# A change to a kernel

A Trainium2 kernel in Tile. Each change is traced through the code before it is run; then its result is given, and at the end why.

## The inputs

From the reference program:

~~~python
D_MODEL = 1024
BATCH = 1
SEQ = 4096
DEPTH = 1
DEC_BATCH = 8
DEC_SEQ = 4
PAST_LEN = 16384
PAGE_SIZE = 128
N_GROUPS = 4
GROUP_W = D_MODEL // N_GROUPS
MIX_W = N_GROUPS * GROUP_W
N_IN_BLOCKS = 12
IN_W = N_IN_BLOCKS * GROUP_W
SSM_CH = 16
SSM_GROUPS = GROUP_W // SSM_CH
SSM_STATE = 64
CONV_K = 3
HEAD_DIM = 64
SB_HEADS = GROUP_W // HEAD_DIM
SB_BIAS_INIT = -6.0
MEM_HEADS = 4
MEM_HEAD_DIM = GROUP_W // MEM_HEADS
N_MEM = 256
Q_BLOCK = 128
EPS = 1e-6
DT_MIN = 1e-3
DT_MAX = 1e-1
kernel_name = "hymba_s5_conv_stickbreak_mem_step"
~~~

The reference program's inputs, by name, type and shape:

~~~text
x_prompt: float32 [1, 4096, 1024]
x_sample: float32 [8, 4, 1024]
cache_sb_k: float32 [1280, 1, 128, 4, 64]
cache_sb_v: float32 [1280, 1, 128, 4, 64]
state_ssm_re: float32 [8, 1, 16, 64]
state_ssm_im: float32 [8, 1, 16, 64]
state_conv: float32 [8, 1, 2, 256]
cache_mem_k: float32 [8, 1, 256, 4, 64]
cache_mem_v: float32 [8, 1, 256, 4, 64]
page_table: int32 [8, 128]
mem_prompt: float32 [1, 256, 1024]
norm_g: float32 [1, 1024]
w_in: float32 [1, 1024, 3072]
w_out: float32 [1, 1024, 1024]
group_norm_g: float32 [1, 4, 256]
ssm_lambda_re: float32 [1, 16, 64]
ssm_lambda_im: float32 [1, 16, 64]
ssm_b_re: float32 [1, 16, 64, 16]
ssm_b_im: float32 [1, 16, 64, 16]
ssm_c_re: float32 [1, 16, 16, 64]
ssm_c_im: float32 [1, 16, 16, 64]
ssm_log_dt: float32 [1, 16]
ssm_d: float32 [1, 256]
ssm_w_glu: float32 [1, 256, 256]
conv_w: float32 [1, 3, 256]
sb_bias: float32 [1, 4]
w_mem_kv: float32 [1, 1024, 512]
final_norm_g: float32 [1024]
~~~

## The kernel

This version passes the check below. Parts that the changes do not touch are left out, as marked.

~~~python
import math
from contextlib import ExitStack
import concourse.bass as bass
import concourse.tile as tile
from concourse import mybir
from concourse._compat import with_exitstack
# ... lines 7 to 12 stand in the diff
PSUM = bass.MemoryType.PSUM
DRAM = bass.MemoryType.DRAM
SEQ, DM, GW = 4096, 1024, 256
KT = DM // 128
CH = 512
NCH = SEQ // CH
EPS = 1e-6
A_U, A_G, B_B, B_C, B_X, B_G, C_Q, C_K, C_V, C_G, M_Q, M_G = range(12)
def dap(ap, off, dims):
    return bass.AP(tensor=ap.tensor, offset=ap.offset + off, ap=dims)
@with_exitstack
def hymba_kernel(ctx: ExitStack, tc: tile.TileContext, x_p, x_s, cache_k, cache_v, s_re, s_im, s_conv,
# ... lines 25 to 31 left out
    mm, tr = nc.tensor.matmul, nc.tensor.transpose
    V, S, P, SP = nc.vector, nc.scalar, nc.gpsimd, nc.sync
    def act(out, in_, f=AF.Copy, **kw):
        return S.activation(out, in_, f, **kw)
    def tt(eng, out, a, b, op):
        return eng.tensor_tensor(out=out, in0=a, in1=b, op=op)
    cst = ctx.enter_context(tc.tile_pool(name="cst", bufs=1))
    dram = ctx.enter_context(tc.tile_pool(name="dram", bufs=1, space=DRAM))
    qscr = dram.tile([2, GW, SEQ], F32, name="qscr")
    kscr = dram.tile([2, GW, SEQ], F32, name="kscr")
    vscr = dram.tile([8, 2, 128, 4, 128], F32, name="vscr")
    gscr = dram.tile([GW, SEQ], F32, name="gscr")
    ascr = dram.tile([GW, SEQ], F32, name="ascr")
    mscr = [dram.tile([4, 128, 8, 128], F32, name=f"mscr{i}") for i in range(8)]
    hscr = dram.tile([32, 12 * GW], F32, name="hscr")
    yscr = dram.tile([8, 4, GW], F32, name="yscr")
    cscr = dram.tile([8, 6, GW], F32, name="cscr")
    PW = 5 * 128 + 2 * 129
    pack_d = dram.tile([128, 16, PW], F32, name="pack_d")
    ident = cst.tile([128, 128], F32, name="ident")
# ... lines 52 to 58 left out
    b4 = cst.tile([128, 4], F32, name="b4")
    nb4 = cst.tile([128, 4], F32, name="nb4")
# ... lines 61 to 64 left out
    def small_loads():
        SP.dma_start(b4, dap(sb_bias, 0, [[0, 128], [1, 4]]))
# ... lines 67 to 69 left out
    def biases():
        V.tensor_scalar(nb4, b4, -1.0, None, op0=ALU.mult)
        for h in range(4):
            V.tensor_copy(bdc[32 * h:32 * h + 32, 0:1], b4[32 * h:32 * h + 32, h:h + 1])
        V.tensor_scalar(bdc[:, 1:2], bdc[:, 0:1], -1.0, None, op0=ALU.mult)
    ycs = cst.tile([32, GW], F32, name="ycs")
    carry = cst.tile([128, 16], F32, name="carry")
    V.memset(carry, 0.0)
    bg = []
    def finish(g):
        for _ in g:
            pass
        if g in bg:
            bg.remove(g)
    def run_bg(skip=None):
        for g in list(bg):
            if g is not skip and next(g, "end") == "end":
                bg.remove(g)
    p1 = ExitStack()
    sb = p1.enter_context(tc.tile_pool(name="sb1", bufs=1))
    sx = ctx.enter_context(tc.tile_pool(name="sx", bufs=1, side="right"))
    ps = p1.enter_context(tc.tile_pool(name="ps1", bufs=1, space=PSUM))
    def ev(dt=F32, name="ev"):
        return sb.tile([128, 512], dt, tag="ev", name=name, bufs=5)
    def m4(name, shape=(128, 2, 512)):
        return sb.tile(list(shape), F32, tag="m4", name=name, bufs=5)
    def m8(name, shape=(128, 2, 1024)):
        return sb.tile(list(shape), F32, tag="m8", name=name, bufs=1)
    def trp(name="trp"):
        return ps.tile([128, 4, 128], F32, tag="tr", name=name, bufs=2)
    def msp(name="msp"):
        return ps.tile([128, 512], F32, tag="ms", name=name, bufs=2)
    ngr = sb.tile([128, DM], F32, name="ngr")
    wgl = cst.tile([128, 2, GW], F32, name="wgl")
    def consts():
        jp = ev(I32)[:, 0:128]
        P.iota(jp, pattern=[[1, 128]], base=0, channel_multiplier=-1)
        V.tensor_scalar(ident, jp, 0.0, None, op0=ALU.is_equal)
        t1 = ev()[:, 0:128]
        V.tensor_scalar(jmat, jp, 64.0, None, op0=ALU.is_equal)
# ... lines 110 to 115 left out
        tt(V, sel, ident[:, 0:33:32], ident[:, 64:97:32], ALU.add)
    def masks():
        pi = ev(I32)[:, 0:2]
        P.iota(pi[:, 0:1], pattern=[[0, 1]], base=0, channel_multiplier=1)
        pf = ev()[:, 0:5]
        pi, pj = pi[:, 0:1], pi[:, 1:2]
        V.tensor_scalar(pj, pi, 15, 2, op0=ALU.bitwise_and, op1=ALU.logical_shift_right)
        V.tensor_copy(pf[:, 0:1], pj)
        V.tensor_scalar(pj, pi, 5, None, op0=ALU.logical_shift_right)
        V.tensor_copy(pf[:, 1:2], pj)
        V.tensor_scalar(pj, pi, 3, None, op0=ALU.bitwise_and)
        V.tensor_copy(pf[:, 2:3], pj)
        V.tensor_scalar(pj, pi, 16, None, op0=ALU.bitwise_and)
# ... lines 129 to 136 left out
    def x_stats(x, n=128, then=lambda f: f()):
        ss = sb.tile([128, 4], F32, tag="ss", name="ss", bufs=4)
        for k in range(2):
            act(ev()[0:n], x[0:n, k * 512:(k + 1) * 512], AF.Square, accum_out=ss[0:n, k:k + 1])
        tt(V, ss[0:n, 0:1], ss[0:n, 0:1], ss[0:n, 1:2], ALU.add)
        V.tensor_scalar(ss[0:n, 0:1], ss[0:n, 0:1], 1.0 / DM, EPS, op0=ALU.mult, op1=ALU.add)
        tt(P, ss[0:n, 2:3], ss[0:n, 0:1], nhalf[0:n, 0:1], ALU.pow)
        then(lambda: V.scalar_tensor_tensor(x[0:n], x[0:n], ss[0:n, 2:3], ngr[0:n], op0=ALU.mult, op1=ALU.mult))
    xq = {}
    def x_tile(name="xt", dt=F32):
        return sx.tile([128, DM], dt, tag="xt", name=name, bufs=4)
# ... lines 148 to 150 left out
    def x_split(i, k4):
# ... lines 152 to 154 left out
        for k in range(4):
            tr(t[:, k, :], xs[:, (k4 * 4 + k) * 128:(k4 * 4 + k + 1) * 128], ident)
        hi = xh[:, k4 * 4:k4 * 4 + 4, 0, t0:t0 + 128]
        act(hi, t)
        tt(V, xh[:, k4 * 4:k4 * 4 + 4, 1, t0:t0 + 128], t, hi.bitcast(F32), ALU.subtract)
    def w_load(col):
        stg = sb.tile([128, KT, 128], F32, tag="stg", name="stg", bufs=2)
        SP.dma_start(stg, w_in[col // 128])
        return stg
    def w_split(stg, eng):
        whl = sb.tile([128, 2, KT, 128], F32R, tag="whl", name="whl", bufs=2)
        act(whl[:, 0], stg)
        lows.append(lambda: tt(eng, whl[:, 1], stg, whl[:, 0].bitcast(F32), ALU.subtract))
        return whl[:, 0], whl[:, 1]
    def proj(w, xh, o, t0, t1, between):
        hi, lo = w
        n = 4 if t1 - t0 > 256 else 2
        b = 4 - n
        for k in range(KT):
            mm(o[:, t0:t1], hi[:, k, :], xh[:, k, 0, t0:t1], start=(k == 0), stop=False)
            mm(o[:, t0:t1], hi[:, k, :], xh[:, k, 1, t0:t1], start=False, stop=False)
            mm(o[:, t0:t1], lo[:, k, :], xh[:, k, 0, t0:t1], start=False, stop=(k == KT - 1))
            if (k + 1) % (KT // n) == 0 and k + 1 < KT:
# ... lines 178 to 181 left out
    xsT = smpt[:, 0:256].rearrange("p (k n) -> p k n", k=KT)
    def sample_load():
        xt = x_tile()
        SP.dma_start(xt[0:32, :], x_s.rearrange("s t d -> (s t) d"))
        return xt
    def sample_x(xt):
        ti = ev(I32)[:, 0:128]
        P.iota(ti, pattern=[[0, 4], [1, 32]], base=128, channel_multiplier=-1)
        V.tensor_scalar(ti, ti, 31, None, op0=ALU.bitwise_and)
        V.tensor_scalar(rsum, ti, 0.0, None, op0=ALU.is_equal)
        x_stats(xt, 32)
    def sample_turn(xt):
        t = trp("xT")
        for k in range(KT):
            tr(t[:, k // 4, k % 4 * 32:k % 4 * 32 + 32], xt[0:32, k * 128:(k + 1) * 128], ident[0:32, 0:32])
        V.tensor_copy(smpt[:, 0:256], t[:, 0:2, :].rearrange("p a b -> p (a b)"))
    def sample_proj(stg, blk, ft):
        o = msp("sp")
        for k in range(KT):
            r = k % 4 * 32
            mm(o[r:r + 32, 0:128], xsT[:, k, :], stg[:, k, :], start=(k < 4), stop=(k >= 4))
        part = sb.tile([128, 128], F32, tag="ub", name="part", bufs=2)
        act(part, o[:, 0:128])
        soon.append(lambda: soon.append(lambda: soon.append(lambda: sample_sum(part, blk, ft))))
    def sample_sum(part, blk, ft):
        o = msp("ss")
        mm(o[:, 0:128], rsum, part, start=True, stop=True)
        if C_Q <= blk <= C_V:
            hq_done.append(blk)
            dst = hq[:, blk - C_Q, ft * 128:(ft + 1) * 128]
        else:
            dst = sb.tile([128, 128], F32, tag=f"r{ft + 1}", name="dst", bufs=1)
        act(dst, o[:, 0:128])
        if blk == C_Q:
            soon.append(lambda: dec_ready(ft))
        soon.append(lambda: SP.dma_start(hscr[:, blk * GW + ft * 128: blk * GW + ft * 128 + 128], dst[0:32]))
    def silu(o, then):
        sg = ev()
        act(sg, o, AF.Sigmoid)
# ... lines 221 to 230 left out
    def merge_gen(Y, b, c, sqs):
        so = msp("so")
# ... lines 233 to 255 left out
    def split_store(o, dst, ft, tok):
        hi = ev(F32R)
        act(hi, o)
        soon.append(lambda: split_rest(o, hi, dst, ft, tok))
    def split_rest(o, hi, dst, ft, tok):
        lo = ev(F32R)
# ... lines 262 to 264 left out
    def natural_gen(f, ft, tok, dsts):
# ... lines 266 to 271 left out
        for d in dsts:
            dst = vscr[tok // 512, ft] if d is None else \
# ... lines 274 to 279 left out
        return sb.tile(list(shape), F32, name=name)
# ... lines 281 to 297 left out
        V.tensor_scalar(out, out, 1.0, None, op0=ALU.add)
        ki = kis_
        V.tensor_scalar(k, k, 127.0, None, op0=ALU.add)
        V.tensor_copy(ki, k)
        V.tensor_scalar(ki, ki, 23, None, op0=ALU.logical_shift_left)
# ... lines 303 to 316 left out
    def ssm_setup():
# ... lines 318 to 320 left out
        def T(name, n=1):
            used[0] += n
            return pad[:, used[0] - n:used[0], :].rearrange("p a b -> p (a b)")
# ... lines 324 to 358 left out
        sn, sh, cs = T("sn"), T("sh"), T("cs")
        act(sn, r, AF.Sin)
        act(sh, r, AF.Sin, scale=0.5)
# ... lines 362 to 383 left out
        V.tensor_scalar(fhi, f8, 16384.0, None, op0=ALU.mult)
# ... lines 385 to 390 left out
        bri, bir, b1, b2, bu, x1, x2 = (big[:, q, :].rearrange("p (g c) -> p g c", g=16) for q in range(7))
        for dst, top, bot in ((bri, b_re, b_im), (bir, b_im, b_re)):
# ... lines 393 to 480 left out
        return sb.tile([128, PW], F32, tag="pkt", name=name, bufs=3)
    def rotations():
        it = ev()[:, 0:129]
        P.iota(it, pattern=[[1, 129]], base=0, channel_multiplier=0, allow_small_or_imprecise_dtypes=True)
# ... lines 485 to 505 left out
    def ssm_gen(ufs, sc):
# ... lines 507 to 523 left out
        for ft in range(2):
# ... lines 525 to 537 left out
            for k in range(9):
                if pend is not None:
                    pk_, ub_, pp, kk = pend
# ... lines 541 to 561 left out
                xt = trp("xx")
# ... lines 563 to 565 left out
                cs, sn = pkt[:, 640:769], pkt[:, 769:898]
# ... lines 567 to 591 left out
        hp = msp("hp")
# ... lines 593 to 663 left out
        for hp in range(2):
            for i in range(2):
                tr(t[:, 2 * hp + i, :], mk[:, 0, i, hp * 128:(hp + 1) * 128], ident)
        for hp in range(2):
# ... lines 668 to 670 left out
    def mem_gen(mq, Y, hp):
        pts, mxs = [], []
        def scale(t):
# ... lines 674 to 684 left out
        def score(t):
# ... lines 686 to 688 left out
            mx = sb.tile([128, 8], F32, tag="mx", name="mx", bufs=4)
# ... lines 690 to 692 left out
            for h in range(2):
                act(p[:, h, :], s2[:, h * 256:(h + 1) * 256], AF.Exp, scale=0.125, bias=mx[:, 2 + h:3 + h],
                    accum_out=mx[:, 4 + h:5 + h])
# ... lines 696 to 748 left out
    U_G = 2
    NU = 32 // U_G
# ... lines 751 to 760 left out
        P.iota(io, pattern=[[0, 1]], base=0, channel_multiplier=1)
        V.tensor_scalar(io, io, 31, None, op0=ALU.bitwise_and)
# ... lines 763 to 772 left out
        P.indirect_dma_start(out=kq[j], out_offset=None, in_=ck_rows,
                             in_offset=bass.IndirectOffsetOnAxis(ap=idxk[:, u // NU, gg:gg + 1], axis=0))
# ... lines 775 to 799 left out
        P.iota(ti, pattern=[[0, 32], [1, 4]], base=128, channel_multiplier=-1)
        V.tensor_scalar(ti, ti, 3, None, op0=ALU.bitwise_and)
        V.tensor_scalar(lq, ti, 0.0, None, op0=ALU.is_equal)
        for o_ in oms:
# ... lines 804 to 807 left out
        P.iota(ti, pattern=[[0, 4], [1, 32]], base=0, channel_multiplier=-1)
        perm_o = ev()[0:16, 0:128]
        V.tensor_scalar(perm_o, ti, 0.0, None, op0=ALU.is_equal)
        P.iota(ti, pattern=[[4, 4], [100, 2], [0, 4], [1, 4]], base=0, channel_multiplier=-1)
        V.tensor_scalar(pt2, ti, 0.0, None, op0=ALU.is_equal)
# ... lines 813 to 820 left out
    def dec_q(ft):
        qt = sb.tile([128, 128], F32, tag="qT", name="qt", bufs=1)
# ... lines 823 to 826 left out
    def dec_new():
        big = m4("new", (128, 1024))[0:32]
        used = [0]
        def T(name, w):
            used[0] += w
            return big[:, used[0] - w:used[0]]
        qT, kT = T("qT", 256), T("kT", 256)
# ... lines 834 to 842 left out
        bt, om, tx, mk, wt = T("bt", 128), T("om", 128), T("tx", 132), T("mk", 32), qT[:, 0:128]
# ... lines 844 to 849 left out
        P.affine_select(out=mk, in_=mk, pattern=[[-1, 32]], compare_op=ALU.is_gt, fill=0.0, base=0,
                        channel_multiplier=1)
        m3 = mk.rearrange("p (s t) -> p s t", s=8)
        P.affine_select(out=m3, in_=m3, pattern=[[4, 8], [0, 4]], compare_op=ALU.is_gt, fill=0.0, base=4,
                        channel_multiplier=-1)
# ... lines 855 to 877 left out
        P.affine_select(out=sm, in_=sm, pattern=[[-4, 8]], compare_op=ALU.is_ge, fill=0.0, base=0,
                        channel_multiplier=1)
        P.affine_select(out=sm, in_=sm, pattern=[[4, 8]], compare_op=ALU.is_gt, fill=0.0, base=4,
                        channel_multiplier=-1)
# ... lines 882 to 891 left out
    def dec_end(s, to, tend):
        ob = osb
# ... lines 894 to 898 left out
        V.tensor_scalar(t4, hmask, tend, None, op0=ALU.mult)
# ... lines 900 to 913 left out
    def decode():
        nu = 8 * NU
        n = U_G * nu
        W = U_G * 128
# ... lines 918 to 924 left out
                kts[j] = sb.tile([128, 1024], F32, tag="kT", name="kT", bufs=2)
# ... lines 926 to 934 left out
        to = wt = wT = None
        Ts = {}
        for j in range(n + 6):
# ... lines 938 to 940 left out
            if g == 0 and 1 <= u <= nu:
                c = u - 1
                om = oms[c % 2]
                T = Ts[c] = sb.tile([128, W + 1], F32, tag="dT", name="dT", bufs=3)
                V.tensor_tensor_scan(T[:, ::-1], om[:, ::-1], om[:, ::-1],
                                     1.0 if c % NU == 0 else Ts[c - 1][:, 0:1], op0=ALU.mult, op1=ALU.bypass)
                wt = sb.tile([128, W], F32, tag="dw", name="dw", bufs=2)
# ... lines 948 to 956 left out
            if g == 0 and 2 <= u <= nu + 1:
                c = u - 2
                s, w = divmod(c, NU)
                if w == 0:
                    to = ps.tile([128, GW], F32, tag="dO", name="dO", bufs=1)
# ... lines 962 to 968 left out
            if g == 1 and 1 <= u <= nu:
                for k in range(U_G):
                    tr(t[:, k, :], wt[:, k * 128:(k + 1) * 128], ident)
                wT = sb.tile([128, 4, U_G, 16], F32, tag="dwT", name="dwT", bufs=2)
# ... lines 973 to 976 left out
            if g == 1 and j < n:
                om = oms[u % 2]
                bt = sb.tile([128, W], F32, tag="dbt", name="dbt", bufs=1)
                act(om[:, 0:W].rearrange("p (g i x) -> p g x i", g=U_G, x=4), zv, AF.Sigmoid, scale=-0.125,
                    bias=bdc[:, 1:2])
                act(bt.rearrange("p (g i x) -> p g x i", g=U_G, x=4), zv, AF.Sigmoid, scale=0.125, bias=bdc[:, 0:1])
    qst_t, kst_t, vt_t = {}, {}, {}
# ... lines 984 to 986 left out
        qst_t[qc, hp] = t
    def load_keys(qc, hp, kb, t):
        SP.dma_start(t.bitcast(F32), kscr[:, hp * 128:(hp + 1) * 128, kb * 512:(kb + 1) * 512].rearrange("l p n -> p l n"))
        kst_t[qc, hp, kb] = t
    xh = sb.tile([128, KT, 2, 512], F32R, name="xh")
    dec = dict(gen=None, acc=0.0)
    def dec_step(k):
        dec["acc"] += k
        while dec["gen"] is not None and dec["acc"] >= 1.0:
            dec["acc"] -= 1.0
            if next(dec["gen"], "end") == "end":
                dec["gen"] = None
    RATE = 1.42
    sl_ = dict(k=0, now=[])
    fast = []
    def slot():
# ... lines 1003 to 1007 left out
        if k == 1:
            sl_["now"] = list(bg)
        for n, g in enumerate(sl_["now"]):
            if (n % 2 == k // 2 or g in fast) and g in bg and next(g, "end") == "end":
                bg.remove(g)
# ... lines 1013 to 1017 left out
    seq = [(c,) + x for c in range(NCH) for x in (order1 if 0 < c < NCH - 1 else order7 if c else order0)]
    stgs, whls, pjs, ufs = {}, {}, {}, {}
    st = {}
    def w_fetch(i):
        if i < len(seq):
            _, blk, ft = seq[i]
            stgs[i] = w_load(blk * GW + ft * 128)
# ... lines 1025 to 1027 left out
    def w_sample(i):
        stg = stgs.pop(i)
        if seq[i][0] == 0:
            sample_proj(stg, *seq[i][1:])
    jobs, lows, soon = [], [], []
    def x_job():
        if jobs:
            x_split(*jobs.pop(0))
    def catch_up():
        for _ in range(len(soon)):
            soon.pop(0)()
    def between(b):
        catch_up()
        if lows and b >= 1:
            lows.pop(0)()
        slot()
        x_job()
    def part(i, t0, t1):
        if i not in pjs:
            pjs[i] = ps.tile([128, 512], F32, tag="pj", name="pj", bufs=2)
        proj(whls[i], xh, pjs[i], t0, t1, between)
    hq_done = []
    def dec_ready(ft):
        dec_q(ft)
        if ft:
            dec["gen"] = decode()
    def post(i):
        c, blk, ft = seq[i]
        o = pjs.pop(i)
# ... lines 1057 to 1060 left out
        elif blk in (C_K, C_V):
# ... lines 1062 to 1065 left out
            bg.append(natural_gen(f, ft, tok, [o_k2] if blk == C_K else [o_v2, None]))
        elif blk == A_U:
# ... lines 1068 to 1070 left out
            if c % 2 and ft:
# ... lines 1072 to 1075 left out
                st["ssm"] = ssm_gen(dict(ufs), c // 2)
                bg.append(st["ssm"])
                if c == NCH - 1:
                    fast.append(st["ssm"])
        elif blk == M_Q:
            mq = sb.tile([128, 512], F32, tag="mq", name="mq", bufs=2)
            act(mq, o)
            if ft == 0:
# ... lines 1084 to 1088 left out
                bg.append(chain(st["mem"]))
            st["mem"].append(mem_gen(mq, st["Ym"], ft))
        elif blk == B_C:
            conv_c(o, ft, c)
        elif blk == B_X:
            conv_x(o, ft, c)
        elif blk == B_B:
# ... lines 1096 to 1098 left out
        elif blk in (B_G, M_G):
# ... lines 1100 to 1105 left out
            def gated(sl, sq=st["sq"]):
                sq[ft] = gate(Y[:, ft, :], sl, b, ft)
                if ft:
                    bg.append(merge_gen(Y, b, c, sq))
# ... lines 1110 to 1115 left out
    SP.dma_start(ngr, dap(norm_g, 0, [[0, 128], [1, DM]]))
# ... lines 1117 to 1124 left out
    lows.pop(0)()
# ... lines 1126 to 1138 left out
    bg.append(dec_consts())
# ... lines 1140 to 1144 left out
    def new_keys():
        while len(hq_done) < 6:
# ... lines 1147 to 1150 left out
    while i < len(seq):
        c, k = divmod(i, npc)
        if k in (0, npc - 2):
            for z in range(2):
                for j in range(2):
# ... lines 1156 to 1160 left out
                    if i == z == 0 and j == 1:
                        sample_turn(xst)
                        dec_index()
                        fast.append(first())
                        bg.extend(fast + [new_keys()])
# ... lines 1166 to 1172 left out
                    new = [4 * c + 2, 4 * c + 3] if (k, z, j) == (0, 0, 0) else \
                        [4 * c + 4, 4 * c + 5] if (k, z, j) == (npc - 2, 1, 0) and c + 1 < NCH else []
# ... lines 1175 to 1184 left out
        else:
# ... lines 1186 to 1188 left out
            if 14 <= k < 18 and c + 1 < NCH:
                x_load(4 * c - 10 + k)
            if 17 <= k < 21 and c + 1 < NCH:
                x_stats(xq[4 * c - 13 + k], then=soon.append)
            if c == NCH - 1 and k == 18:
                load_q(0, 0)
                load_keys(0, 0, 0, x_tile("k0", F32R).rearrange("p (l n) -> p l n", l=2))
            part(i, 0, 512)
            post(i)
            slot()
            i += 1
    catch_up()
    catch_up()
    while bg or dec["gen"] is not None:
        run_bg()
        dec_step(1.0)
# ... lines 1205 to 1311 stand in the diff
            act(sq, ya[0], AF.Square)
            sqs2.append(sq)
            if hp == 1:
                bg.append(merge_c(qc, y, list(sqs2)))
                sqs2.clear()
    sqs2 = []
    done_c = set()
    def merge_c(qc, y, sq):
        so = mtf("so")
        for ft in range(2):
            for hf in range(2):
                r = 64 * ft + 32 * hf
                mm(so[r:r + 32, 0:256], ones32, sq[ft][:, hf * 256:hf * 256 + 256], start=True, stop=True)
        ssb = ev2()[:, 0:256]
        act(ssb, so[:, 0:256])
        for ft in range(2):
            sl = ev2()
            SP.dma_start(sl, gscr[ft * 128:(ft + 1) * 128, qc * 512:(qc + 1) * 512])
            V.scalar_tensor_tensor(y[:, ft, :], y[:, ft, :], gnc[:, 4 + ft:5 + ft], sl, op0=ALU.mult, op1=ALU.mult)
        yield
        tp = mtf("rt")
# ... lines 1333 to 1336 left out
        V.tensor_scalar(rr, tp[:, 0:4], 1.0 / GW, EPS, op0=ALU.mult, op1=ALU.add)
        tt(P, rr, rr, nhalf[:, 0:4], ALU.pow)
        yield
        yield
        bc = mtf("bc")
        for t in range(4):
            tr(bc[:, t * 128:(t + 1) * 128], rr[:, t:t + 1].to_broadcast([128, 128]), ident)
        for ft in range(2):
            tt(V, y[:, ft, :], y[:, ft, :], bc, ALU.mult)
            SP.dma_start(mscr[qc][:, :, 4 + ft, :].rearrange("t p n -> p t n"),
                         y[:, ft, :].rearrange("p (t n) -> p t n", t=4))
# ... lines 1348 to 1354 stand in the diff
            for k in range(KT):
# ... lines 1356 to 1381 stand in the diff
        act(mt[:, :, 0, :], mr)
        tt(V, mt[:, :, 1, :], mr, mt[:, :, 0, :].bitcast(F32), ALU.subtract)
        yield
        yield from out_unit(mt, xt, 128, o_yp[0, t * 128:(t + 1) * 128, :])
    ost = dict(t=0, gen=None, nxt=None, acc=0.0, done=0, split=False)
    def out_ready():
        if ost["nxt"] is None and ost.get("sample") is not None:
            ost["nxt"] = out_sample(ost.pop("sample"))
            next(ost["nxt"])
        if ost["nxt"] is None and ost["t"] < 4 * NCH and ost["t"] // 4 in done_c:
            ost["nxt"] = out_tile(ost["t"])
            next(ost["nxt"])
            ost["t"] += 1
    def out_step(n):
        ost["acc"] += n
        while ost["acc"] >= 1.0:
            if ost["gen"] is None:
                if ost["nxt"] is None:
                    out_ready()
                    ost["acc"] = min(ost["acc"], 1.0)
                    return ost["nxt"] is not None
                ost["gen"], ost["nxt"] = ost["nxt"], None
                if not ost["split"]:
                    next(ost["gen"])
                ost["split"] = False
# ... lines 1407 to 1413 stand in the diff
                ost["gen"] = None
        return True
    def sample_gen():
        def T(shape=(32, GW), name="g1"):
            return sb.tile(list(shape), F32, tag="g1", name=name, bufs=8)
        def T2K(shape, name="g2"):
            return sb.tile(list(shape), F32, tag="g2", name=name, bufs=3)
        def hload(blk):
            t = T()
            SP.dma_start(t, hscr[:, blk * GW:(blk + 1) * GW])
            return t
        msT = sb.tile([128, KT, 32], F32, tag="msT", name="msT", bufs=1)
        def merge(y, b, gblk):
            g, q, gn = hload(gblk), T(), T()
            SP.dma_start(gn, dap(gng, b * GW, [[0, 32], [1, 256]]))
            r = sb.tile([32, 2], F32, tag="smr", name="smr", bufs=2)
            yield
            act(q, y, AF.Square, accum_out=r[:, 0:1])
            V.tensor_scalar(r[:, 0:1], r[:, 0:1], 1.0 / GW, EPS, op0=ALU.mult, op1=ALU.add)
            tt(P, r[:, 1:2], r[:, 0:1], nhalf[0:32, 0:1], ALU.pow)
            act(q, g, AF.Sigmoid)
# ... lines 1435 to 1439 left out
            t = mtp()
            for k in range(2):
                tr(t[:, k, 0:32], y[:, k * 128:(k + 1) * 128], ident[0:32, 0:32])
            V.tensor_copy(msT[:, 2 * b:2 * b + 2, :], t[:, 0:2, 0:32])
# ... lines 1444 to 1454 left out
        for j in range(3):
            sh, cw = T(), T()
            SP.dma_start(cw, dap(conv_w, j * GW, [[0, 32], [1, 256]]))
# ... lines 1458 to 1471 left out
        t = mtp()
        tr(t[:, 0, :], h0r.rearrange("p a b -> p (a b)"), ident)
# ... lines 1474 to 1476 left out
        for q in range(8):
            for z in range(2):
# ... lines 1479 to 1485 left out
                t = mtp()
                for g in range(2):
                    tr(t[:, g, 0:8], us[:, g].rearrange("s j c -> s (j c)"), ident[0:8, 0:8])
# ... lines 1489 to 1493 left out
        for q in range(8):
# ... lines 1495 to 1498 left out
            t = mtp()
            for k in range(2):
# ... lines 1501 to 1506 left out
                mm(o, ident, hl[:, 0, g, :], start=False, stop=False)
# ... lines 1508 to 1515 left out
        t = mtp()
        tr(t[:, 0, :], hn.rearrange("p s g -> p (s g)"), ident)
# ... lines 1518 to 1525 left out
        V.tensor_scalar(a, a, 0.044715, 1.0, op0=ALU.mult, op1=ALU.add)
        tt(V, a, a, y, ALU.mult)
        act(a, a, AF.Sigmoid, scale=2.0 * math.sqrt(2.0 / math.pi))
        tt(V, y, y, a, ALU.mult)
        yield
        t = mtp()
        for k in range(2):
            tr(t[:, k, 0:32], y[:, k * 128:(k + 1) * 128], ident[0:32, 0:32])
# ... lines 1534 to 1536 left out
        o = mtf("glu")
        for k in range(2):
            mm(o[0:32, 0:GW], yT[:, k, :], wgl[:, k, :], start=(k == 0), stop=(k == 1))
        act(a, o[0:32, 0:GW], AF.Sigmoid)
        yield
        tt(V, y, y, a, ALU.mult)
        yield from merge(y, 0, A_G)
        q = hload(M_Q)
        yield
        t = mtp()
        for k in range(2):
            tr(t[:, k, 0:32], q[:, k * 128:(k + 1) * 128], ident[0:32, 0:32])
        qT = T((128, 2, 32))
        V.tensor_copy(qT, t[:, 0:2, 0:32])
# ... lines 1551 to 1557 stand in the diff
            m_ = mqs[s % 2]
            for h in range(4):
                r = slice(h % 2 * 64, h % 2 * 64 + 64)
                if s >= 2:
                    V.memset(m_[r, h, 4 * s - 8:4 * s - 4], 0.0)
                V.tensor_copy(m_[r, h, 4 * s:4 * s + 4], qT[r, h // 2, 4 * s:4 * s + 4])
            yield
            t = mtp()
            for hp in range(2):
                for i in range(2):
                    tr(t[:, 2 * hp + i, :], km[:, i, hp * 128:(hp + 1) * 128], ident)
# ... lines 1569 to 1582 stand in the diff
        t = mtp()
        for i in range(2):
            tr(t[:, i, :], p[:, i * 128:(i + 1) * 128], ident)
        pT = T((128, 8, 2, 16))
        for i in range(2):
            V.tensor_copy(pT[:, :, i, :].rearrange("p s (h q) -> p h s q", h=4),
                          t[:, i, :].rearrange("p (h s q) -> p h s q", h=4, s=8))
        e2 = T((128, 48))
        V.memset(e2, 0.0)
        for k in range(4):
            V.tensor_scalar(e2[:, 16 + 4 * k:20 + 4 * k], e_big[:, 28:32], pmask[:, k:k + 1], None, op0=ALU.mult)
        yield
        obs = []
        vms = {}
        def vload(s):
            if s < 8:
                vms[s] = T2K((128, 2, GW))
                SP.dma_start(vms[s], cmem_v[s, 0].rearrange("(i p) h d -> p i (h d)", p=128))
        vload(0)
# ... lines 1602 to 1618 stand in the diff
            obs.append(ob)
        yield
        o = mtf("ym")
        for z in range(2):
            mm(o[0:32, 0:GW], e2[:, 16 - 16 * z:48 - 16 * z], obs[z], start=(z == 0), stop=(z == 1))
        y = T()
        V.tensor_copy(y, o[0:32, 0:GW])
# ... lines 1626 to 1632 stand in the diff
        V.memset(mt.bitcast(F32), 0.0)
        act(mt[:, :, 0, 0:32], msT)
# ... lines 1635 to 1677 stand in the diff
        'cache_mem_k', 'cache_mem_v', 'page_table', 'mem_prompt', 'norm_g', 'w_in', 'w_out', 'group_norm_g',
        'ssm_lambda_re', 'ssm_lambda_im', 'ssm_b_re', 'ssm_b_im', 'ssm_c_re', 'ssm_c_im', 'ssm_log_dt', 'ssm_d',
        'ssm_w_glu', 'conv_w', 'sb_bias', 'w_mem_kv', 'final_norm_g']
_OUTS = [(1, 4096, 1024), (8, 4, 1024), (1, 1, 4096, 4, 64), (1, 1, 4096, 4, 64), (1, 1, 16, 64), (1, 1, 16, 64),
         (1, 1, 2, 256), (1, 1, 256, 4, 64), (1, 1, 256, 4, 64), (8, 1, 4, 4, 64), (8, 1, 4, 4, 64),
         (8, 1, 16, 64), (8, 1, 16, 64), (8, 1, 2, 256)]
def _lay(name, a):
    if name in ('w_in', 'w_mem_kv'):
        return a.reshape(KT, 128, -1, 128).transpose(2, 1, 0, 3)
    return a
def kernel(**inputs):
# ... lines 1689 to 1695 left out
    for name in _INS:
        a = _np.ascontiguousarray(_lay(name, inputs[name]))
        arrays[f"in_{name}_dram"] = a
        args.append(nc.dram_tensor(f"in_{name}_dram", a.shape, _mybir.dt.from_np(a.dtype), kind="ExternalInput").ap())
    for i, shape in enumerate(_OUTS):
        args.append(nc.dram_tensor(f"out_{i}_dram", shape, _mybir.dt.float32, kind="ExternalOutput").ap())
# ... lines 1702 to 1705 left out
~~~

## The check

Each version is built for the chip and then run in the instruction-level simulator with its race detector on. The run must end, and the outputs must be finite and agree with the reference within bounds. A version can fail by a data race, a semaphore race, a deadlock, NaN or inf, wrong values, a read of memory that it has not written, or a refusal by the build. The simulator fills memory that was never written with NaN and refuses most reads of bytes that still belong to an earlier tile. Tile gives a tile its slot at its first write; tiles of one tag take their slots in the order in which the code first writes them, while other ready work may be reordered; a deadlock over slots is found when the kernel is built. The race detector takes semaphore waits and drains, with what follows from them, as order. Queue order serves between TensorE's matmuls and transposes, except in the row-tile case below; on another engine it does not order a compute instruction's write after an earlier compute instruction's read, whatever the distance. It also counts as data races, when nothing orders them, two engines on one PSUM bank and 32-partition quadrant, reads included; two matmuls from different row tiles of one tiling mode into one bank and quadrant; and two Pool instructions in which different Q7 cores both read or both write the same 16 partitions, the cores being counted from each operand's start partition. A wait on an engine's compute instruction covers its earlier compute instructions. Most reads of SBUF or PSUM bytes last written under another tensor's name are refused, padding included.

## Change 1, to the kernel above

~~~diff
--- before.py
+++ after.py
@@ -7,6 +7,7 @@
 F32 = mybir.dt.float32
 F32R = mybir.dt.float32r
 I32 = mybir.dt.int32
+BF16 = mybir.dt.bfloat16
 AF = mybir.ActivationFunctionType
 ALU = mybir.AluOpType
 AX = mybir.AxisListType
@@ -1205,107 +1206,130 @@
     p1.close()
     sb = ctx.enter_context(tc.tile_pool(name="sb2", bufs=1, reuse_waits="tile"))
     ps = ctx.enter_context(tc.tile_pool(name="ps2", bufs=1, space=PSUM, reuse_waits="tile"))
-    for tag, n, w in (("mt", 2, 2048), ("fg", 1, 1024), ("msT", 1, 256), ("yb", 2, 1024), ("x2", 2, 1024),
+    for tag, n, w in (("mt", 2, 2048), ("fg", 1, 1024), ("msT", 1, 256), ("x2", 3, 1024),
                       ("ev2", 4, 512), ("g1", 8, 256), ("rr2", 2, 32)):
         sb.tile([128, w], F32, tag=tag, name=tag, bufs=n)
     def ev2(dt=F32, name="ev2"):
         return sb.tile([128, 512], dt, tag="ev2", name=name, bufs=4)
     def wop(name="wo"):
         if ost.get("tail"):
-            return ps.tile([128, 512], F32, tag="z", name=name, bufs=3)
+            return ztile(name)[:, 0, :]
         return ps.tile([128, 512], F32, tag="wo", name=name, bufs=1)
     def wtp(name="wt"):
-        return ps.tile([128, 4, 128], F32, tag="wt", name=name, bufs=3)
-    def mtp(name="m2"):
-        return ps.tile([128, 4, 128], F32, tag="wt", name=name, bufs=3)
+        return ps.tile([128, 4, 128], F32, tag="wt", name=name, bufs=2)
+    mtp = wtp
+    def ztile(name="z"):
+        return ps.tile([128, 2, 512], F32, tag="z", name=name, bufs=2)
     def mtf(name):
         return mtp(name).rearrange("p a b -> p (a b)")
     blocks = [(qc, hp, kb) for qc in range(NCH) for hp in range(2) for kb in range(qc, -1, -1)]
     def load_v2(qc, hp, kb, eng=SP):
-        v = sb.tile([128, 4, 128], F32, tag="vt2", name="vt2", bufs=3)
+        v = sb.tile([128, 4, 128], F32, tag="vt2", name="vt2", bufs=2)
         eng.dma_start(v, vscr[kb, hp])
         vt_t[qc, hp, kb] = v
     def load_kv(*b):
-        load_keys(*b, sb.tile([128, 2, 512], F32R, tag="kst", name="kst", bufs=3))
-        load_v2(*b)
-    load_v2(*blocks[0], P)
+        load_keys(*b, sb.tile([128, 2, 512], F32R, tag="kst", name="kst", bufs=2))
     wo = sb.tile([128, KT, 2, DM], F32R, name="wo")
     fg = sb.tile([128, DM], F32, tag="fg", name="fg", bufs=1)
     SP.dma_start(fg, dap(fin_g, 0, [[0, 128], [1, DM]]))
     def wout_gen():
         for k in range(KT):
-            stg = sb.tile([128, DM], F32, tag="x2", name="stg2", bufs=2)
+            stg = sb.tile([128, DM], F32, tag="x2", name="stg2", bufs=3)
             SP.dma_start(stg, w_out[0, k * 128:(k + 1) * 128, :])
             act(wo[:, k, 0, :], stg)
             tt(V, wo[:, k, 1, :], stg, wo[:, k, 0, :].bitcast(F32), ALU.subtract)
             yield
-    om2 = [sb.tile([128, 513], F32, name=f"om2_{i}") for i in range(2)]
+    idr = sb.tile([128, 128], F32R, name="idr")
+    maskr = sb.tile([128, 128], F32R, name="maskr")
+    V.tensor_copy(idr, ident)
+    mkf = ev2()[:, 0:128]
+    V.memset(mkf, 0.0)
+    P.affine_select(out=mkf, in_=mkf, pattern=[[-1, 128]], compare_op=ALU.is_gt, fill=-1e30, base=0,
+                    channel_multiplier=1)
+    V.tensor_copy(maskr, mkf)
+    om2 = [sb.tile([128, 2, 513], F32, name=f"om2_{i}") for i in range(2)]
     for o_ in om2:
-        V.memset(o_[:, 512:513], 1.0)
+        V.memset(o_[:, :, 512:513], 1.0)
     cy = sb.tile([128, 8], F32, name="cy")
     ya = {}
     Yc = {}
-    def stage_a(i, qc, hp, kb, qt):
-        ks = kst_t[qc, hp, kb]
-        diag = kb == qc
-        n = (qt + 1) * 128 if diag else 512
-        ws = []
-        qs = qst_t[qc, hp]
-        zs = [ps.tile([128, 512], F32, tag="z", name="z", bufs=3) for h in range(2)]
-        for lq_, lk in ((0, 0), (0, 1), (1, 0)):
-            for h in range(2):
-                r = slice(64 * h, 64 * h + 64)
-                mm(zs[h][:, 0:n], qs[r, lq_, qt * 128:(qt + 1) * 128], ks[r, lk, 0:n],
-                   start=(lq_ + lk == 0), stop=(lq_ == 1))
-        for h in range(2):
-            z, hd = zs[h], 2 * hp + h
-            om = om2[h]
-            T = sb.tile([128, 513], F32, tag="T2", name="T2", bufs=2)
-            c = cy[:, 2 * qt + h:2 * qt + h + 1]
-            bt = sb.tile([128, 512], F32, tag="bt2", name="bt2", bufs=4)
-            act(om[:, 0:n], z[:, 0:n], AF.Sigmoid, scale=-0.125, bias=nb4[:, hd:hd + 1])
-            act(bt[:, 0:n], z[:, 0:n], AF.Sigmoid, scale=0.125, bias=b4[:, hd:hd + 1])
+    def blocks_of(qc, kb, qp):
+        return (2 * qp + 1, 2 * qp + 2) if kb == qc else (4, 4)
+    def scores(qc, hp, kb, qp):
+        qs, ks, diag = qst_t[qc, hp], kst_t[qc, hp, kb], kb == qc
+        nb = blocks_of(qc, kb, qp)
+        zs = [ztile() for h in range(2)]
+        for j in range(2):
+            n, q0 = 128 * nb[j], (2 * qp + j) * 128
+            for lq_, lk in ((0, 0), (0, 1), (1, 0)):
+                for h in range(2):
+                    r = slice(64 * h, 64 * h + 64)
+                    mm(zs[h][:, j, 0:n], qs[r, lq_, q0:q0 + 128], ks[r, lk, 0:n],
+                       start=(lq_ + lk == 0), stop=(lq_ == 1 and not diag))
+        if diag:
+            for j in range(2):
+                for h in range(2):
+                    mm(zs[h][:, j, 128 * nb[j] - 128:128 * nb[j]], idr, maskr, start=False, stop=True)
+        return zs
+    def stage_a(z, qc, hp, kb, qp, h):
+        diag, hd, om = kb == qc, 2 * hp + h, om2[h]
+        nb = blocks_of(qc, kb, qp)
+        T = sb.tile([128, 2, 513], F32, tag="T2", name="T2", bufs=2)
+        bt = sb.tile([128, 2, 512], F32, tag="bt2", name="bt2", bufs=4)
+        c = 4 * h + 2 * qp
+        for sign, to, b in ((-0.125, om, nb4), (0.125, bt, b4)):
             if diag:
-                P.affine_select(out=om[:, n - 128:n], in_=om[:, n - 128:n], pattern=[[-1, 128]],
-                                compare_op=ALU.is_gt, fill=1.0, base=0, channel_multiplier=1)
-                P.affine_select(out=bt[:, n - 128:n], in_=bt[:, n - 128:n], pattern=[[-1, 128]],
-                                compare_op=ALU.is_gt, fill=0.0, base=0, channel_multiplier=1)
-                if n < 512:
-                    V.memset(om[:, n:n + 1], 1.0)
-            o = om[:, 0:n + 1]
-            V.tensor_tensor_scan(T[:, 0:n + 1][:, ::-1], o[:, ::-1], o[:, ::-1],
-                                 1.0 if diag else c, op0=ALU.mult, op1=ALU.bypass)
-            if kb:
-                P.tensor_copy(c, T[:, 0:1])
-            tt(P if (2 * i + h) % 8 in (1, 5) else V, bt[:, 0:n], bt[:, 0:n], T[:, 1:n + 1], ALU.mult)
-            ws.append(bt)
-        return ws, n
-    wts, cnt = {}, [0]
-    def stage_b(qt, ws, n):
-        for h in range(2):
+                for j in range(2):
+                    n = 128 * nb[j]
+                    act(to[:, j, 0:n], z[:, j, 0:n], AF.Sigmoid, scale=sign, bias=b[:, hd:hd + 1])
+            else:
+                act(to[:, :, 0:512], z, AF.Sigmoid, scale=sign, bias=b[:, hd:hd + 1])
+        for j in range(2):
+            n = 128 * nb[j]
+            if n < 512:
+                V.memset(om[:, j, n:n + 1], 1.0)
+            o = om[:, j, 0:n + 1]
+            V.tensor_tensor_scan(T[:, j, 0:n + 1][:, ::-1], o[:, ::-1], o[:, ::-1],
+                                 1.0 if diag else cy[:, c + j:c + j + 1], op0=ALU.mult, op1=ALU.bypass)
+        if kb:
+            P.tensor_copy(cy[:, c:c + 2], T[:, :, 0])
+        if diag:
+            for j in range(2):
+                n = 128 * nb[j]
+                tt(P if j else V, bt[:, j, 0:n], bt[:, j, 0:n], T[:, j, 1:n + 1], ALU.mult)
+        else:
+            tt(P, bt, bt, T[:, :, 1:513], ALU.mult)
+        return bt
+    def stage_b(w, qc, hp, kb, qp, h):
+        nb = blocks_of(qc, kb, qp)
+        wT = sb.tile([128, 4, 2, 128], F32, tag="wT2", name="wT2", bufs=3)
+        for p in range((nb[1] + 1) // 2):
             t = wtp()
-            cnt[0] += 1
-            for k in range(n // 128):
-                tr(t[:, k, :], ws[h][:, k * 128:(k + 1) * 128], ident)
-            if qt % 2 == 0:
-                wts[h] = sb.tile([128, 4, 2, 128], F32, tag="wT2", name="wT2", bufs=4)
-            (act if h or cnt[0] % 8 == 1 else V.tensor_copy)(wts[h][:, 0:n // 128, qt % 2, :], t[:, 0:n // 128, :])
-        return dict(wts)
-    def stage_c(qc, hp, kb, qt, wTs):
-        if kb == qc and qt == 1:
+            done = []
+            for kk in range(2):
+                for j in range(2):
+                    if 2 * p + kk < nb[j]:
+                        k = 2 * p + kk
+                        tr(t[:, 2 * kk + j, :], w[:, j, k * 128:(k + 1) * 128], ident)
+                        done.append(2 * kk + j)
+            to = wT[:, 2 * p:2 * p + 2].rearrange("p k j n -> p (k j) n")
+            f = V.tensor_copy if h == 0 and p == 0 else act
+            for lo, hi in ([(0, 4)] if len(done) == 4 else [(0, 2), (3, 4)]):
+                f(to[:, lo:hi, :], t[:, lo:hi, :])
+        return wT
+    def stage_c(wTs, qc, hp, kb, qp):
+        if kb == qc and qp == 0:
             ya[0] = ps.tile([128, 512], F32, tag="ya", name="ya", bufs=1)
         v = vt_t[qc, hp, kb]
-        last = qt % 2 == 0
-        q1 = qt - 1 if last else qt
-        nk = q1 + 1 if kb == qc else 4
-        for k in range(2, nk) if last else range(min(nk, 2)):
-            q0 = q1 if kb == qc and k == nk - 1 else q1 - 1
+        nb = blocks_of(qc, kb, qp)
+        for k in range(nb[1]):
+            j0 = int(k >= nb[0])
             for h in range(2):
-                mm(ya[0][h * 64:h * 64 + 64, q0 * 128:(q1 + 1) * 128], v[:, k, h * 64:h * 64 + 64],
-                   wTs[h][:, k, q0 - q1 + 1:2, :].rearrange("p a b -> p (a b)"),
-                   start=(kb == qc and qt == 1 and k == 0), stop=(kb == 0 and k == nk - 1),
+                mm(ya[0][h * 64:h * 64 + 64, (2 * qp + j0) * 128:(2 * qp + 2) * 128], v[:, k, h * 64:h * 64 + 64],
+                   wTs[h][:, k, j0:2, :].rearrange("p a b -> p (a b)"),
+                   start=(kb == qc and qp == 0 and k == 0), stop=(kb == 0 and k == nb[1] - 1),
                    skip_group_check=True)
-        if kb == 0 and qt == 4:
+        if kb == 0 and qp == 1:
             y = Yc.setdefault(qc, sb.tile([128, 2, 512], F32, tag="Yc", name="Yc", bufs=1) if hp == 0 else None)
             act(y[:, hp, :], ya[0])
             sq = sb.tile([128, 512], F32, tag="sq2", name="sq2", bufs=2)
@@ -1348,7 +1372,6 @@
         yield
         done_c.add(qc)
     def out_unit(mt, xt, rows, dst):
-        yb = sb.tile([128, DM], F32, tag="yb", name="yb", bufs=2)
         for half in range(2):
             o = wop()
             cs = slice(half * 512, half * 512 + 512)
@@ -1356,26 +1379,27 @@
                 mm(o, mt[:, k, 0, :], wo[:, k, 0, cs], start=(k == 0), stop=False)
                 mm(o, mt[:, k, 0, :], wo[:, k, 1, cs], start=False, stop=False)
                 mm(o, mt[:, k, 1, :], wo[:, k, 0, cs], start=False, stop=(k == KT - 1))
-                if k == KT // 2 - 1:
+                if k % 2 and k < KT - 1:
                     yield
-            tt(V, yb[0:rows, cs], o[0:rows], xt[0:rows, cs], ALU.add)
+            tt(V, xt[0:rows, cs], o[0:rows], xt[0:rows, cs], ALU.add)
             if half == 0:
                 yield
-        bg.append(out_norm(yb, xt, rows, dst))
-    def out_norm(yb, xt, rows, dst):
+        bg.append(out_norm(xt, rows, dst))
+    def out_norm(xt, rows, dst):
         yield
         ss = sb.tile([128, 2], F32, tag="ss2", name="ss2", bufs=3)
-        act(xt[0:rows], yb[0:rows], AF.Square, accum_out=ss[0:rows, 0:1])
+        junk = sb.tile([128, DM], BF16, tag="ev2", name="junk", bufs=4)
+        act(junk[0:rows], xt[0:rows], AF.Square, accum_out=ss[0:rows, 0:1])
         V.tensor_scalar(ss[0:rows, 0:1], ss[0:rows, 0:1], 1.0 / DM, EPS, op0=ALU.mult, op1=ALU.add)
         tt(P, ss[0:rows, 1:2], ss[0:rows, 0:1], nhalf[0:rows, 0:1], ALU.pow)
         yield
-        V.scalar_tensor_tensor(yb[0:rows], yb[0:rows], ss[0:rows, 1:2], fg[0:rows], op0=ALU.mult, op1=ALU.mult)
-        yield
-        SP.dma_start(dst, yb[0:rows])
+        V.scalar_tensor_tensor(xt[0:rows], xt[0:rows], ss[0:rows, 1:2], fg[0:rows], op0=ALU.mult, op1=ALU.mult)
+        yield
+        SP.dma_start(dst, xt[0:rows])
     def out_tile(t):
         mr = sb.tile([128, KT, 128], F32, tag="mr", name="mr", bufs=1)
         SP.dma_start(mr, mscr[t // 4][t % 4])
-        xt = sb.tile([128, DM], F32, tag="x2", name="xt2", bufs=2)
+        xt = sb.tile([128, DM], F32, tag="x2", name="xt2", bufs=3)
         SP.dma_start(xt, x_p[0, t * 128:(t + 1) * 128, :])
         yield
         mt = sb.tile([128, KT, 2, 128], F32R, tag="mt", name="mt", bufs=2)
@@ -1407,7 +1431,7 @@
                 out_ready()
             ost["acc"] -= 1.0
             ost["done"] += 1
-            if ost["done"] % 4 == 3 and ost["nxt"] is not None and not ost["split"]:
+            if ost["done"] % 8 == 6 and ost["nxt"] is not None and not ost["split"]:
                 next(ost["nxt"])
                 ost["split"] = True
             if next(ost["gen"], "end") == "end":
@@ -1551,7 +1575,7 @@
         mqs = [T((128, 4, 32)) for _ in range(2)]
         for m_ in mqs:
             V.memset(m_, 0.0)
-        so = ps.tile([128, 512], F32, tag="z", name="sms", bufs=3)
+        p = T((128, GW))
         for s in range(8):
             km = T2K((128, 2, GW))
             SP.dma_start(km, cmem_k[s, 0].rearrange("(i p) h d -> p i (h d)", p=128))
@@ -1569,14 +1593,18 @@
             kT = T2K((128, 2, GW))
             V.tensor_copy(kT.rearrange("p a (i m) -> p (a i) m", i=2), t)
             yield
+            so = mtf("sms")
             for h in range(4):
-                mm(so[32 * h:32 * h + 32, 0:GW], m_[:, h, :], kT[:, h // 2, :], start=(s == 0), stop=(s == 7),
-                   skip_group_check=True)
-        p = T((128, GW))
+                mm(so[32 * h:32 * h + 32, 0:GW], m_[:, h, :], kT[:, h // 2, :], start=True, stop=True)
+            if s:
+                tt(V, p, so[:, 0:GW], p, ALU.add)
+            else:
+                V.tensor_copy(p, so[:, 0:GW])
+        yield
         mx = sb.tile([128, 4], F32, name="smx")
-        V.tensor_reduce(mx[:, 0:1], so[:, 0:GW], axis=AX.X, op=ALU.max)
+        V.tensor_reduce(mx[:, 0:1], p, axis=AX.X, op=ALU.max)
         V.tensor_scalar(mx[:, 1:2], mx[:, 0:1], -0.125, None, op0=ALU.mult)
-        act(p, so[:, 0:GW], AF.Exp, scale=0.125, bias=mx[:, 1:2], accum_out=mx[:, 2:3])
+        act(p, p, AF.Exp, scale=0.125, bias=mx[:, 1:2], accum_out=mx[:, 2:3])
         V.reciprocal(mx[:, 3:4], mx[:, 2:3])
         V.tensor_scalar(p, p, mx[:, 3:4], None, op0=ALU.mult)
         yield
@@ -1602,17 +1630,16 @@
         vload(1)
         for z in range(2):
             yield
-            o = ps.tile([128, 512], F32, tag="z", name="smv", bufs=3)
+            ob = T((128, GW))
+            V.memset(ob, 0.0)
             for k in range(4):
                 s = 4 * z + k
                 vm = vms.pop(s)
                 vload(s + 2)
                 yield
+                o = mtf("smv")
                 for i in range(2):
                     mm(o[32 * k:32 * k + 16, 0:GW], pT[:, s, i, :], vm[:, i, :], start=(i == 0), stop=(i == 1))
-            ob = T((128, GW))
-            V.memset(ob, 0.0)
-            for k in range(4):
                 r = slice(32 * k, 32 * k + 16)
                 tt(V, ob[r].rearrange("p (h d) -> p h d", h=4), o[r, 0:GW].rearrange("p (h d) -> p h d", h=4),
                    hmask[r, :, None].to_broadcast([16, 4, 64]), ALU.mult)
@@ -1626,7 +1653,7 @@
         yield from merge(y, 3, M_G)
         ost["sample"] = msT
     def out_sample(msT):
-        xt = sb.tile([128, DM], F32, tag="x2", name="xt_s", bufs=2)
+        xt = sb.tile([128, DM], F32, tag="x2", name="xt_s", bufs=3)
         SP.dma_start(xt[0:32], x_s.rearrange("s t d -> (s t) d"))
         yield
         mt = sb.tile([128, KT, 2, 128], F32R, tag="mt", name="mt_s", bufs=2)
@@ -1635,43 +1662,44 @@
         tt(V, mt[:, :, 1, 0:32], msT, mt[:, :, 0, 0:32].bitcast(F32), ALU.subtract)
         yield
         yield from out_unit(mt, xt, 32, o_ys.rearrange("s t d -> (s t) d"))
-    units = [(qc, hp, kb, qt) for (qc, hp, kb) in blocks for qt in range(4)]
+    units = [(qc, hp, kb, qp) for (qc, hp, kb) in blocks for qp in range(2)]
     nu = len(units)
     smp = sample_gen()
     bg.append(smp)
-    sa, sbq = {}, {}
-    LAG = 2
-    for i in range(nu + LAG + 2):
-        j = i - LAG
-        if 0 <= j < nu:
-            ws, n = sa.pop(j)
-            sbq[j] = stage_b(units[j][3], ws, n)
+    ws, wTs = {}, {}
+    def outs(i, parts):
         if i < nu:
-            qc, hp, kb, qt = units[i]
-            if qt == 0:
-                bi = i // 4
+            out_step(max(0.0, 8.0 * (4 * NCH - 5) - ost["done"]) / (nu - i) / parts)
+    for i in range(nu + 2):
+        if i >= 2:
+            wTs[i - 2, 1] = stage_b(ws.pop((i - 2, 1)), *units[i - 2], 1)
+        if i < nu:
+            qc, hp, kb, qp = units[i]
+            zs = scores(*units[i])
+            if qp == 0:
+                bi = i // 2
+                load_v2(*blocks[bi], SP if i else P)
                 if bi + 1 < len(blocks):
                     load_kv(*blocks[bi + 1])
                     if blocks[bi + 1][:2] != (qc, hp):
                         load_q(*blocks[bi + 1][:2])
-            sa[i] = stage_a(i, qc, hp, kb, qt)
+            ws[i, 0] = stage_a(zs[0], *units[i], 0)
+        outs(i, 2)
+        if 1 <= i <= nu:
+            wTs[i - 1, 0] = stage_b(ws.pop((i - 1, 0)), *units[i - 1], 0)
         if i < nu:
-            out_step(max(0.0, 4.0 * (4 * NCH - 5) - ost["done"]) / (nu - i))
-        if i == 5:
+            ws[i, 1] = stage_a(zs[1], *units[i], 1)
+        if i >= 2:
+            stage_c([wTs.pop((i - 2, h)) for h in range(2)], *units[i - 2])
+        outs(i, 1)
+        if i == 2:
             bg.append(wout_gen())
-        run_bg(smp if i < 10 or i % 2 else None)
-        if j >= 1:
-            qc, hp, kb, qt = units[j - 1] if j - 1 < nu else units[-1]
-            if qt % 2 and j - 1 < nu:
-                stage_c(qc, hp, kb, qt, sbq[j - 1])
-            elif j >= 2:
-                qc, hp, kb, qt = units[j - 2]
-                stage_c(qc, hp, kb, qt + 1, sbq[j - 2])
+        run_bg()
     ost["tail"] = True
     while bg:
         run_bg()
-        out_step(1.0)
-    while out_step(1.0) or bg:
+        out_step(2.0)
+    while out_step(2.0) or bg:
         run_bg()
     assert ost["t"] == 4 * NCH and ost["gen"] is None
 _INS = ['x_prompt', 'x_sample', 'cache_sb_k', 'cache_sb_v', 'state_ssm_re', 'state_ssm_im', 'state_conv',
~~~

### Trace

1. Hunks in order.
- A `BF16` name is added.
- Pool list: `yb` goes and `x2` goes from 2 to 3.
- PSUM: `wt` goes from 3 to 2; `z` becomes [128,2,512] with 2 bufs; tail `wop` uses half of a `z` tile.
- `vt2` and `kst` go from 3 to 2; `load_v2` leaves `load_kv`.
- New `idr`, `maskr`; `om2` and `T2` become [128,2,513], `bt2` [128,2,512], `wT2` 3 bufs.
- `scores`, `stage_a`, `stage_b`, `stage_c` work on pairs of query tiles (`qp`).
- `out_unit` and `out_norm` work in place in `xt`, with a bf16 `junk` under `ev2`; a tile takes 8 steps.
- The sample's scores and values use `mtf` tiles.
- The driver loop runs over 144 units.

2. PSUM space. `wo` 1, `wt` 2, `ya` 1, `z` 2 × 4096 B = 4 banks: 8 of 8. Each `zs[h][:, j, 0:n]` lies in one bank, since j steps 2048 B. Fits.

3. SBUF space. Per partition, the change is: `yb` -8192, `x2` +4096, `vt2` -2048, `kst` -4096, `idr`/`maskr` +1024, `om2` +4104, `T2` +4104, `bt2` +8192, `wT2` -4096. Net +3088 B.
Printed `sb2` tiles: `mt` 16384, `fg` 4096, `msT` 1024, `x2` 12288, `ev2` 8192, `g1` 8192, `rr2` 256, `vt2` 4096, `kst` 8192, `wo` 65536, `idr`/`maskr` 1024, `om2` 8208, `cy` 32, `T2` 8208, `bt2` 16384, `wT2` 12288, `Yc` 4096, `sq2` 4096, `g2` 6144, `mr` 4096, small ones 56. Sum 192888. `sx` adds 16384, and printed `cst` tiles (`ident`, `wgl`, `ycs`, `carry`, `b4`, `nb4`) add 3680. Total 212952 B.
The Trainium skill's SBUF page gives about 208 KiB = 212992 B after a 16 KiB descriptor scratch. Only 40 B remain for `nhalf`, `gnc`, `ones32`, `e_big` and others, whose declarations are left out. The lines that create `nc` are also left out, so the scratch actually reserved is not visible. This stays open as the main risk of a refusal.

4. Is the mask right? `affine_select` keeps 0 where p - j > 0, else -1e30. `idr.T @ maskr` adds it to the last 128 columns, whose bits the `start` matmul has set. Then sigmoid(-0.125·z) = 1 and sigmoid(0.125·z) = 0, the two old fills. All finite; 0 × -1e30 is zero. Values agree.

5. Does the mask matmul race with the scores? The scores for h use rows 0:64 or 64:128, each h in its own tile's banks; the mask matmul uses all 128 rows. The detector's PSUM case needs two row tiles of one tiling mode; a 128-row matmul is of another mode, and it comes later in the TensorE queue. The Trainium skill states that matmuls start and complete in program order. Its narrower column range ends an open group without `skip_group_check`; j has a bank of its own, so no other group is open there. Some risk stays with the group check.

6. `stage_a`, diagonal, qp=0: n = 128 and 256. Column n of `om` is set to 1 before the scan; for qp=1, n = 384 and 512, column 512 set at the start. A full block's activation writes 0:512 and leaves column 512. The scan writes `T` 0:n+1, and the carry reads `T[:, :, 0]`. `cy` index 4h+2qp+j covers 0..7 without overlap. Pool touches SBUF only, all from partition 0. Closed.

7. `stage_b`, nb=(1,2): p=0 writes slots 0, 1, 3 and copies `(0,2),(3,4)`, so slot 2 is never read. nb=(3,4): p=0 is full, p=1 again 0, 1, 3. One engine reads each `wt` tile. `stage_c` takes `j0 = int(k >= nb[0])`: k=1 at qp=0 reads j=1 only, k=3 at qp=1 likewise. Every read slot is written.

8. `ya`: the one `start` at qp=0, k=0 clears the bank's bits on that h's two quadrants. Columns 256:512 have clear bits when qp=1 arrives, so its k=0 overwrites; later ones add. At k=1 of qp=0 only columns 128:256 add. The sums are right.

9. Slots of the pipeline. `wT2`: at iteration i, (i-2,0), (i-2,1), (i-1,0) live, 3 of 3, before `stage_c`. `bt2`: at most 3 of 4. `z`: both tiles of i-1 were read by `stage_a` before `scores(i)`. `vt2`: at i=2b, block b-2's last `stage_c` was at 2b-1, so 2 suffice. `kst`: block b+1 loads after `scores` of block b-1 ended. Last trips: i=144 makes (143,0), i=145 makes (143,1) and runs `stage_c` 143. No key is missing.

10. Is `wo` written before use? `wout_gen` is appended at i=2 and advances once per iteration: k=7 at i=9. Unit 3 ends with `stage_c` at i=5; `merge_c` then needs at least five calls, so `done_c.add(0)` is at i=9 at the earliest. `outs` precedes `run_bg`, so the first projection is at i=10. Closed.

11. Can `x2` deadlock? One tile now lives through `out_norm`, about four `run_bg` calls, while a new tile may be asked for each unit. The fourth load can stand earlier in the code than the store that frees its slot. That store depends on `ss2`, `junk` and `fg`, none of which depends on the waiting load, and ready work may pass it. No cycle. `junk` is 1024 × 2 B = 2048 B, the size of an `ev2` slot, and `accum_out` stays fp32.

12. Step count: yields at k=1,3,5 in each half, one between halves, plus the early split: 8 steps, matching `% 8 == 6` and `8.0 * (4 * NCH - 5)`. The split happens on the next tile only.

13. Sample. For each s, four matmuls fill all 128 partitions with start and stop; `m_` keeps zeros outside columns 4s..4s+3, so `p` sums correctly, and s=0 writes it first. `tt(V, p, so, p)` has one PSUM input. In `smv` only rows 32k..32k+15 are written and read; `ob` is cleared beforehand. `g1` in the score loop holds `qT`, two `mqs` and `p`, within 8. `wt` with 2 bufs: each printed tile is drained before the generator's next yield; the recurrence's tile `o` is in left-out lines.

14. Weighing. No race, stale read or wrong index is found. The riskiest new access is the mask matmul into `z`, closed by TensorE order and the set bits of its bank. The largest doubt is SBUF space, which depends on left-out lines, followed by the group check. The forecast is that it passes, with a build refusal as the alternative.

Verdict before the run: it passes the check (chance of passing: 62 in 100).

### Result

The version was refused by the build.

~~~text
ValueError: Not enough space for pool "sb2" with 188.59375 kb per partition, max_allocated=0 in MemoryType.SB. There was 185.96875 kb per partition left
  Pool allocated at kernel.py:1207
  line 1731, in kernel: hymba_kernel(tc, *args)
~~~

## Trying a fix

Pool `sb2` asks for 188.59375 kb per partition and 185.96875 kb are left: 193120 B against 190432 B, so 2688 B are missing. Step 3 left this space open. Its net of +3088 B comes chiefly from the paired tiles; the line that makes `bt2` [128, 2, 512] with `bufs=4` alone adds 8192 B. A repair has to free 2688 B without starving the pipeline. At the start of iteration i, `ws` holds (i-2,1), (i-1,0) and (i-1,1). `stage_b` consumes one before each of the two `stage_a` calls, so three `bt` tiles are ever live and the fourth slot is spare. Cutting `T2` or `kst` instead would take a buffer that overlaps work.

~~~diff
--- before.py
+++ after.py
@@ -1276,5 +1276,5 @@
         nb = blocks_of(qc, kb, qp)
         T = sb.tile([128, 2, 513], F32, tag="T2", name="T2", bufs=2)
-        bt = sb.tile([128, 2, 512], F32, tag="bt2", name="bt2", bufs=4)
+        bt = sb.tile([128, 2, 512], F32, tag="bt2", name="bt2", bufs=3)
         c = 4 * h + 2 * qp
         for sign, to, b in ((-0.125, om, nb4), (0.125, bt, b4)):
~~~

The pool falls by 4096 B to 189024 B, 1408 B under the space left. The new `bt` of (i,0) waits for the transposes of (i-2,1), and that of (i,1) for those of (i-1,0); both stand earlier in the code, so no slot cycle arises. The refusal may have hidden other faults: the narrower mask matmul that closes a score group, or `wt` with two slots in the left-out recurrence. These weigh more than the smaller `bt2`. Chance of passing: 72 in 100.

The patched version deadlocked.

~~~text
DeadlockException: Deadlock detected!
Tile xt2_26524 (needed by I-26525, InstDMACopy from kernel.py::1403) is waiting for a slot of tag 'x2' of pool 'sb2' (bufs=3); all of that tag's slots are held by xt2_25581, xt2_25926, xt2_26249.
If the tiles on a line above must be live at the same time, raise bufs= for their tag or give some of them another tag.
  line 1730, in kernel: with _tile.TileContext(nc) as tc:
~~~

### A second try, on top of the first

The first fault is gone: the pool now fits, and a deadlock that the refusal hid shows. The load of `xt2_26524` waits for tag `x2`, whose three slots are held. `outs(i, 2)` adds half a rate and `outs(i, 1)` a whole one, about 2.4 steps an iteration, so eight steps take under four iterations, while `out_norm` needs four `run_bg` calls to store. A finished tile's store can thus stand after the load three tiles later. The message names no other waiting tile, so that store is likely kept behind the load on SP; step 11 assumed it could pass. A repair can put the store first. A fourth slot needs 4096 B of the 1408 B left, so the load moves behind the first `yield`, in `out_sample` too.

~~~diff
--- before.py
+++ after.py
@@ -1400,7 +1400,7 @@
         mr = sb.tile([128, KT, 128], F32, tag="mr", name="mr", bufs=1)
         SP.dma_start(mr, mscr[t // 4][t % 4])
+        yield
         xt = sb.tile([128, DM], F32, tag="x2", name="xt2", bufs=3)
         SP.dma_start(xt, x_p[0, t * 128:(t + 1) * 128, :])
-        yield
         mt = sb.tile([128, KT, 2, 128], F32R, tag="mt", name="mt", bufs=2)
         act(mt[:, :, 0, :], mr)
@@ -1654,7 +1654,7 @@
         ost["sample"] = msT
     def out_sample(msT):
+        yield
         xt = sb.tile([128, DM], F32, tag="x2", name="xt_s", bufs=3)
         SP.dma_start(xt[0:32], x_s.rearrange("s t d -> (s t) d"))
-        yield
         mt = sb.tile([128, KT, 2, 128], F32R, tag="mt", name="mt_s", bufs=2)
         V.memset(mt.bitcast(F32), 0.0)
~~~

The load now comes with the split, at `done % 8 == 6`: fourteen steps after the tile that must free its slot ended. That is over five iterations, or seven tail calls, against the four calls of `out_norm`, so the store stands first. Three tiles are live, as many as the slots, and the residual is first read four steps into the projection. Space is unchanged. The score group closed by the narrower mask matmul remains untested and weighs most. Chance of passing: 74 in 100.

The patched version passed the check.

The run confirms that both build faults are gone; the patched version was not run on a chip. The patch cures the fault for the check. It gives up the fourth `bt2` slot and the early residual load. Fewer `yield` lines in `out_norm` could also bring the store forward. "about 2.4 steps an iteration" holds near i = 10; by the formula in `outs` the rate then falls. The hunk in `out_sample` was not tested alone.

## Why change 1 failed

A pool is charged for every slot with each tile rounded up to 32 B per partition, as the message's total shows: the trace's 192888 B lacks 232 B of padding. Before the change the pool asked for 190048 B, so 384 B of headroom protected it.

A slot comes free only after its tile's last use; ready work may pass a waiting load unless it is kept behind that load. That the store waited behind the load on SP is inferred: the message names the load and the slots, not the store. Before, the `Square` activation ended the use of `xt`, two calls ahead of the store from `yb`.

On a chip. The build refuses this version, so no program exists and nothing reaches a chip.

The trace in hindsight. Step 3 went wrong. It reached 212952 B against 212992 B, "Only 40 B remain for `nhalf`, `gnc`, `ones32`, `e_big` and others", and left that open as a doubt. Printed uses after `p1.close()` size those tiles. `mm(so[r:r + 32, 0:256], ones32, ...)` needs 32 columns, 128 B, and `e_big[:, 28:32]` at least another 128 B. Either exceeds 40 B if it is an fp32 tile of its own, which the left-out declarations do not show. The step also left out the padding, worth 232 B in `sb2` and 32 B more for `b4` and `nb4`, and its net +3088 B is +3072 B when padded. With the padding the printed tiles alone take 213216 B, 224 B over the skill page's 208 KiB, so with that scratch reserved the overrun showed without any left-out tile. Step 14 then ranked a sum that could not close below a pass.

Step 11 went wrong too. It saw that "The fourth load can stand earlier in the code than the store that frees its slot" and still concluded "No cycle", because ready work may pass. The first try's run deadlocked on that tag. Placing the load later let the patched version build and pass.

Step 12 counts the early split as one of the eight steps. Seven yields inside `out_unit` and the final return make the eight; the split advances `ost["nxt"]` and adds nothing to `done`. It also missed that the two `outs` calls together add one and a half times the rate.

To carry over. When a change resizes tiles in a pool near the SBUF limit, round every tile up to 32 B and give each tile with an unprinted declaration the least size its printed uses demand; a remainder smaller than those minimums points to a refusal, unless those tiles are views of counted ones. When a tile's last use moves later, check that it still stands in the code before the load that needs its slot; where it does not, it may still pass the waiting load, but that is not certain.
